# A change to a kernel

A Trainium2 kernel in raw Bass. Each change is traced through the code before it is run; then its result is given, and at the end why.

## The inputs

From the reference program:

~~~python
D_MODEL = 1024
BATCH = 1
SEQ = 256
DEPTH = 2
ATTN_WIDTH = D_MODEL // 2
HEAD_DIM = 64
N_ATTN_HEADS = ATTN_WIDTH // HEAD_DIM
DILATED_PATTERNS = ((128, 1), (512, 4), (2048, 16))
REL_BUCKETS = 32
REL_MAX_DISTANCE = 1024
SSM_WIDTH = D_MODEL - ATTN_WIDTH
SSM_GROUP = 16
SSM_GROUPS = SSM_WIDTH // SSM_GROUP
SSM_STATE = 64
STEP_MIN = 1e-3
STEP_MAX = 1e-1
PEER_HEADS = 8
PEER_KEYS = 128
PEER_EXPERTS = PEER_KEYS * PEER_KEYS
PEER_QUERY_DIM = 128
PEER_TOPK = 16
PEER_CHUNK = 128
EPS = 1e-6
NEG_INF = -1e30
kernel_name = "hybrid_dilated_attn_s5_peer_encoder"
_drawn_inputs = setup_inputs
def setup_inputs(seed: int = 0) -> dict:
    key = jax.random.key(seed)
    ks = jax.random.split(key, 24)
    f32 = jnp.float32
    def nrm(k, shape, scale):
        return jax.random.normal(k, shape, f32) * scale
    mix_in = 3 * ATTN_WIDTH + SSM_WIDTH
    ssm_shape = (DEPTH, 2, SSM_GROUPS, SSM_STATE)
    return {
        "x": nrm(ks[0], (BATCH, SEQ, D_MODEL), 1.0),
        "w_in": nrm(ks[1], (DEPTH, D_MODEL, mix_in), D_MODEL ** -0.5),
        "w_out": nrm(ks[2], (DEPTH, D_MODEL, D_MODEL), D_MODEL ** -0.5),
        "rel_bias": nrm(ks[3], (REL_BUCKETS, N_ATTN_HEADS), 0.5),
        "g_attn": 1.0 + nrm(ks[4], (DEPTH, ATTN_WIDTH), 0.05),
        "g_ssm": 1.0 + nrm(ks[5], (DEPTH, SSM_WIDTH), 0.05),
        "norm_mix": 1.0 + nrm(ks[6], (DEPTH, D_MODEL), 0.05),
        "norm_ffn": 1.0 + nrm(ks[7], (DEPTH, D_MODEL), 0.05),
        "lam_re": -0.5 + nrm(ks[8], ssm_shape, 0.01),
        "lam_im": math.pi * jnp.arange(SSM_STATE, dtype=f32) + nrm(ks[9], ssm_shape, 0.01),
        "log_step": jax.random.uniform(ks[10], (DEPTH, 2, SSM_GROUPS), f32,
                                       minval=math.log(STEP_MIN), maxval=math.log(STEP_MAX)),
        "b_re": nrm(ks[11], (DEPTH, 2, SSM_GROUPS, SSM_STATE, SSM_GROUP), (2 * SSM_GROUP) ** -0.5),
        "b_im": nrm(ks[12], (DEPTH, 2, SSM_GROUPS, SSM_STATE, SSM_GROUP), (2 * SSM_GROUP) ** -0.5),
        "c_re": nrm(ks[13], (DEPTH, 2, SSM_GROUPS, SSM_GROUP, SSM_STATE), (2 * SSM_STATE) ** -0.5),
        "c_im": nrm(ks[14], (DEPTH, 2, SSM_GROUPS, SSM_GROUP, SSM_STATE), (2 * SSM_STATE) ** -0.5),
        "d_skip": nrm(ks[15], (DEPTH, SSM_WIDTH), 1.0),
        "w_glu": nrm(ks[16], (DEPTH, SSM_WIDTH, 2 * SSM_WIDTH), SSM_WIDTH ** -0.5),
        "w_query": nrm(ks[17], (DEPTH, D_MODEL, PEER_HEADS * PEER_QUERY_DIM), D_MODEL ** -0.5),
        "sub_keys": nrm(ks[18], (DEPTH, 2, PEER_HEADS, PEER_KEYS, PEER_QUERY_DIM // 2),
                         (PEER_QUERY_DIM // 2) ** -0.5),
        "expert_u": nrm(ks[19], (DEPTH, PEER_EXPERTS, D_MODEL), D_MODEL ** -0.5),
        "expert_v": nrm(ks[20], (DEPTH, PEER_EXPERTS, D_MODEL), PEER_HEADS ** -0.5),
        "norm_final": 1.0 + nrm(ks[21], (D_MODEL,), 0.05),
    }
def setup_inputs(seed=0):
    import zlib
    import numpy as np
    out = dict(_drawn_inputs(seed))
    spreads = {}
    factors = {}
    for name, (base, spread) in spreads.items():
        noise = np.random.default_rng([zlib.crc32(name.encode()), seed]).standard_normal(out[name].shape)
        drawn = base * np.exp(spread * noise) if base else spread * noise
        out[name] = __import__('jax').numpy.asarray(drawn.astype(out[name].dtype))
    for name, factor in factors.items():
        out[name] = (out[name] * factor).astype(out[name].dtype)
    return out
~~~

## The kernel

This version passes the check below. Parts that the changes do not touch are left out, as marked.

~~~python
import concourse.bass as bass
from concourse import mybir
from contextlib import ExitStack
F32 = mybir.dt.float32
F32R = mybir.dt.float32r
U32 = mybir.dt.uint32
ALU = mybir.AluOpType
ACT = mybir.ActivationFunctionType
AX = mybir.AxisListType
P = 128
D = 1024
S = 256
DEPTH = 2
AW = 512
HD = 64
NH = 8
NQ = 4
DC = D // P
TT = S // P
NT = 8
PAIRS = NT // 2
PH = 8
PK = 128
TOPK = 16
EPS = 1e-6
ROUND = 12582912.0
GRID14 = 768.0
TWO_PI_A = 6.28125
TWO_PI_B = 0.0019353071795864769
INV_TWO_PI = 0.15915494309189535
TWO_PI_BELOW = 6.28318501
HALF_PI = 1.5707963267948966
LOWEST = -3.0e38
NCONST = 3 * P + 32
TOEP = 2 * S
HEAD_UPS = 6
EARLY = HEAD_UPS * PH
AHEAD = 8
HOT = 4
SLOTS = 6
BATCHES = 4
N_BATCH = S // HOT
EARLY_LD = EARLY // 4
U_LD = EARLY // 4 + (PK - EARLY) // 2
# ... lines 45 to 50 stand in the diff
WIDE = PK - WIDE_AT
WIDE_AHEAD = 4
assert HOT * BATCHES * PK == 2 * D
assert EARLY % 8 == 0 and AHEAD == 2 * WIDE_AHEAD and (WIDE - WIDE_AHEAD) % 4 == 0
def encoder(nc, x, w_in, w_out, w_glu, w_query, keys, expert_u, expert_v, rel_bias, gains,
            norm_final, ssm_par, ssm_b, ssm_c, consts, bucket_rows, out):
    ctx = ExitStack()
    with ctx:
        def sb(name, shape, dt=F32):
            return ctx.enter_context(nc.sbuf_tensor(name, shape, dt))
        def sem(name):
            return ctx.enter_context(nc.semaphore(name))
        cst = sb("cst", [P, NCONST])
        ident, antiident, iota = cst[:, 0:P], cst[:, P:2 * P], cst[:, 2 * P:3 * P]
        steps_ab = cst[:, 3 * P:3 * P + 32]
        iota16 = cst[:, 2 * P:2 * P + TOPK]
        gain = sb("gain", [P, 28])
        g_mix, g_ffn, g_cat, d_skip = gain[:, 0:8], gain[:, 8:16], gain[:, 16:24], gain[:, 24:28]
        tiny = sb("tiny", [P, 4])
        eps_c, half_pi_c, one_c = tiny[:, 0:1], tiny[:, 1:2], tiny[:, 2:3]
        apart = sb("apart", [P, HOT, PK])
        fence = sb("fence", [P, 5])
        side = sb("side", [P, 3 * 2 * NT * 32])
        sel_T = side[:, 0:3 * S].rearrange("p (k t) -> p k t", k=3)
        h_hl = sb("h_hl", [P, 2, DC, S], F32R)
        u_hl = [sb(f"u_hl{i}", [P, 2, DC, P], F32R) for i in range(2)]
        v_hl = [sb(f"v_hl{i}", [P, 2, D], F32R) for i in range(2)]
        w_hl = [sb(f"w_hl{i}", [P, 2, S], F32R) for i in range(2)]
        u_raw = [sb(f"u_raw{i}", [P, DC, P]) for i in range(2)]
        v_raw_all = sb("v_raw", [P, 2 * D])
        v_raw = [v_raw_all[:, i * D:(i + 1) * D] for i in range(2)]
        u_all = v_raw_all[:, :].rearrange("p (q r t) -> p q r t", q=NQ, r=2)
        act_w = sb("act_w", [P, 2, S])
        hot1 = [v_raw[b // 2][:, b % 2 * HOT * PK:(b % 2 + 1) * HOT * PK].rearrange("p (j n) -> p j n", j=HOT)
                for b in range(BATCHES)]
        hot1_pair = [v_raw[i].rearrange("p (j n) -> p j n", j=2 * HOT) for i in range(2)]
        hot2 = [rows.rearrange("p r t -> p (r t)").rearrange("p (j n) -> p j n", j=HOT)
                for rows in (w_hl[0][:, :, :], w_hl[1][:, :, :], act_w[:, :, :])]
        hot2.append(side[:, 3 * S:3 * S + HOT * PK].rearrange("p (j n) -> p j n", j=HOT))
        early_hl = [u_hl[0][:, :, :, :], u_hl[1][:, :, :, :]] + [
            v_hl[i][:, :, :].rearrange("p r (k n) -> p r k n", k=DC) for i in range(2)]
        iota_ps_cols = slice(S, S + PK)
        h_raw = v_hl[1][:, :, :].rearrange("p r n -> p (r n)").bitcast(F32).rearrange("p (k t) -> p k t", k=DC)
        early_raw = [u_raw[i][:, :, :].rearrange("p k n -> p (k n)") for i in range(2)] + v_raw
        arena = sb("arena", [P, PK * S])
        gates = arena[:, :].rearrange("p (c t) -> p c t", t=S)
        at = [0]
        def take(words):
            at[0] += words
            assert at[0] <= PK * S
            return arena[:, at[0] - words:at[0]]
        xs_f = take(TT * D)
        xs = xs_f.rearrange("p (a n) -> p a n", a=TT)
        angle = take(NQ * NT * 32).rearrange("p (n j) -> p n j", j=32)
        par = take(3 * 32).rearrange("p (k n) -> p k n", k=3)
        sm = take(24 * 32).rearrange("p (k n) -> p k n", k=24)
# ... lines 107 to 158 left out
        assert big + DC * D + TT * D >= EARLY * S
# ... lines 160 to 196 left out
        ps = ctx.enter_context(nc.psum_tensor("ps", [P, 8, 512], F32))
# ... lines 198 to 278 left out
        s_gmul = sem("s_gmul")
        s_gates = sem("s_gates")
        s_u_ld = [sem(f"s_u_ld{i}") for i in range(2)]
        s_v_ld = [sem(f"s_v_ld{i}") for i in range(2)]
        s_vu_ld = [sem(f"s_vu_ld{i}") for i in range(2)]
        s_uv_ld = [sem(f"s_uv_ld{i}") for i in range(2)]
        s_u_hi = sem("s_u_hi")
        s_v_hi = sem("s_v_hi")
        s_u_lo = sem("s_u_lo")
        s_v_lo = sem("s_v_lo")
        s_u_mm = sem("s_u_mm")
# ... lines 290 to 293 left out
        s_wt = sem("s_wt")
# ... lines 295 to 304 left out
        def _(sp):
# ... lines 306 to 347 left out
            def layer(l, more):
                sp.wait_ge(s_layer, 1 + l)
                with sp.Fori(0, NQ - 1) as q:
# ... lines 351 to 371 left out
                def first_u(k):
                    sp.dma_start(early_raw[k], expert_u[bass.ds(l * PK + k, 1), :, :]
# ... lines 374 to 392 left out
                def next_v(c, s):
                    sp.wait_ge(s_v_lo, l * PK + c - 1)
                    load_v(l, c, v_raw[s], s_v_ld[s])
                def early_v(c, k):
                    load_v(l, c, early_raw[k], s_vu_ld[k] if k < 2 else s_v_ld[k - 2])
                def early_u(c, k):
                    sp.dma_start(early_raw[k], expert_u[bass.ds(l * PK + c, 1), :, :]
# ... lines 400 to 408 left out
                with sp.Fori(0, PH // 2 - 1) as hp:
# ... lines 410 to 413 left out
                for c in range(EARLY, EARLY + FREE_AHEAD + 2):
                    sp.wait_ge(s_u_lo, l * SPLIT + c - (3 if c < EARLY + 2 else 1))
                    load_u(l, c, c % 2)
                    if c == EARLY + 1:
                        sp.wait_ge(s_u_mm, 2 + l * PK + EARLY)
                        sp.dma_start(h_raw, hT).then_inc(s_hraw, 16)
                for c in range(EARLY + FREE_AHEAD + 2, EARLY + AHEAD):
                    sp.wait_ge(s_u_mm, 2 + l * PK + c - 1)
                    load_u(l, c, c % 2)
                for s in range(2):
                    sp.wait_ge(s_u_mm, 2 + l * PK + EARLY + AHEAD - 1 + s)
                    early_v(s, s)
                sp.wait_ge(s_hot_free, 4 + (l + 1) * N_BATCH)
                early_v(2, 2)
                early_v(3, 3)
                with sp.Fori(0, EARLY // 4 - 1) as i:
                    for k in range(4):
                        sp.wait_ge(s_v_lo, l * PK + i * 4 + k + 1)
                        early_v(i * 4 + k + 4, k)
                for s in range(2):
                    sp.wait_ge(s_v_lo, l * PK + EARLY - 3 + s)
                    load_u(l, EARLY + AHEAD + s, s)
                for s in range(2):
                    next_v(EARLY + s, s)
                sp.wait_ge(s_wt, l * PK + PAR_READ)
                load_par(l + 1 if more else l)
                for j in range(8):
                    next_v(EARLY + j + 2, j % 2)
                    if j % 2:
                        next_u(WIDE_AT + 2 + j // 2, j // 2 % 2)
                    if j == 0:
                        sp.wait_ge(s_wt, l * PK + EARLY)
# ... lines 446 to 457 left out
                with sp.Fori(0, (WIDE - WIDE_AHEAD - 2) // 2 - 1) as i:
# ... lines 459 to 465 left out
            with sp.Fori(0, DEPTH - 1) as l:
# ... lines 467 to 474 left out
        def _(pe):
# ... lines 476 to 489 left out
            with pe.Fori(0, DEPTH) as l:
# ... lines 491 to 690 left out
                def up(c, hl, bank, o):
# ... lines 692 to 697 left out
                    m.then_inc(s_u_mm, 1)
                def up_wide(c, hl, bank):
# ... lines 700 to 709 left out
                    high(DC - 1).then_inc(s_u_mm, 1)
# ... lines 711 to 713 left out
                def raw_chunk(n):
                    j, k = divmod(n, DC)
                    j += FREE_AHEAD
                    if k == 0:
                        pe.wait_ge(s_u_ld[j % 2], 16 * (l * U_LD + EARLY_LD + j // 2 + 1))
                        if j == FREE_AHEAD:
                            pe.wait_ge(s_hraw, 16 * (l + 1))
                        if j == 4:
                            pe.wait_ge(s_gelu, 2 + l * PK + EARLY)
# ... lines 723 to 725 left out
                    if k == DC - 1:
                        m.then_inc(s_u_mm, 1)
                def up_ahead(c, j, hl):
                    up(c, hl, AHEAD_BANK[j], AHEAD_HALF[j] * S)
                def down(c, s, first=False, last=False):
                    n = l * PK + c
                    pe.wait_ge(s_v_lo, n + 1)
                    pe.wait_ge(s_wt, n + 1)
                    terms = ((0, 0), (0, 1), (1, 0))
                    for a in range(TT):
                        for j, (wp, vp) in enumerate(terms):
                            for half in range(2):
                                m = pe.matmul(ps[:, 2 * a + half, :], w_hl[s][:, wp, a * P:(a + 1) * P],
                                              v_hl[s][:, vp, half * 512:(half + 1) * 512],
                                              start=(first and j == 0), stop=(last and j == 2))
                    m.then_inc(s_v_mm, 1)
                def query(h, s, nth):
                    pe.wait_ge(s_wq[s], 32 * (l * (PH // 2) + nth + 1))
                    for k in range(DC):
                        m = pe.matmul(ps[:, 6, 0:S], wq_slot[s][:, k, :], hT[:, k, :],
                                      start=(k == 0), stop=(k == DC - 1))
                    m.then_inc(s_q, 1)
                def head_scores(h, s):
                    ih = l * PH + h
                    pe.wait_ge(s_qh, ih + 1)
                    pe.wait_ge(s_sc_sb, 1 + ih)
                    for half in range(2):
                        for a in range(TT):
                            m = pe.matmul(ps[:, half, a * PK:(a + 1) * PK],
                                          qh[half * 64:half * 64 + 64, a * P:(a + 1) * P],
                                          key_slot[half * 64:half * 64 + 64, s, :], start=True, stop=True)
                    m.then_inc(s_sc, 1)
                def head(h, s, following, nth):
                    for j in range(HEAD_UPS):
                        up_early(h * HEAD_UPS + j, (s * HEAD_UPS + j) % 4)
                        if following and j == 2:
                            query(h + 1, 1 - s, nth)
                        if following and j == 4:
                            head_scores(h + 1, 1 - s)
                first_query(1)
                pe.wait_ge(s_hlo, TT * (l + 1))
                head_scores(0, 0)
                with pe.Fori(0, PH // 2 - 1) as hp:
                    head(hp * 2, 0, True, hp)
                    head(hp * 2 + 1, 1, True, hp + 1)
                head(PH - 2, 0, True, PH // 2 - 1)
                head(PH - 1, 1, False, 0)
                up_ahead(EARLY, 0, early_hl[0])
                up_ahead(EARLY + 1, 1, early_hl[1])
                pe.wait_ge(s_sel, l + 1)
                for k in range(3):
                    for a in range(TT):
                        m = pe.transpose(ps[:, 2 + k // 2, (k % 2) * S + a * P:(k % 2) * S + (a + 1) * P],
                                         sel[:, k, a, :, :].rearrange("p h j -> p (h j)"), ident)
                m.then_inc(s_seltr, 1)
                up_ahead(EARLY + 2, 2, early_hl[2])
                pe.wait_ge(s_selT, l + 1)
                chunk = 0
                for t in range(N_BATCH):
                    b, batch = t % BATCHES, l * N_BATCH + t
                    pe.wait_ge(s_gates, batch + 2)
                    pe.wait_ge(s_gated, batch + 1)
                    pe.wait_ge(s_hot2[t % 2], l * (N_BATCH // 2) + t // 2 + 1)
                    for j in range(HOT):
                        m = pe.matmul(ps[:, t % GATE_BANKS, j * P:(j + 1) * P], hot2[t % BATCHES][:, j, :].bitcast(F32),
                                      hot1[b][:, j, :], start=True, stop=True)
                    m.then_inc(s_hot_free, 1)
                    if t % 5 < 4 and chunk < RAW * DC:
                        raw_chunk(chunk)
                        chunk += 1
                assert chunk == RAW * DC
                down(0, 0, first=True)
                down(1, 1)
                with pe.Fori(0, EARLY // 2 - 1) as i:
                    for s in range(2):
                        down(i * 2 + s + 2, s)
                for j in range(AHEAD):
                    c = EARLY + j
                    down(c, j % 2)
                    if j % 2:
                        pe.wait_ge(s_gelu, 2 + l * PK + c + 1)
                        up_wide(WIDE_AT + j // 2, early_hl[j // 2 % 2], AHEAD_BANK[j])
                with pe.Fori(0, (WIDE - WIDE_AHEAD) // 4) as i:
                    for j in range(4):
                        c = i * 4 + j + WIDE_AT
                        down(c, j % 2)
                        pe.wait_ge(s_pre_late, l * WIDE + i * 4 + j + 1)
                        up_wide(c + WIDE_AHEAD, early_hl[j % 2], AHEAD_BANK[2 * j])
                for c in range(PK - WIDE_AHEAD, PK):
                    down(c, c % 2, last=(c == PK - 1))
        @block.scalar
        def _(act):
            AHEAD_BANK = (6, 6, 7, 7, 4, 4, 5, 5)
            AHEAD_HALF = (0, 1, 0, 1, 0, 1, 0, 1)
            def fenced(func=ACT.Copy):
                act.activation(fence[0:1, 0:1], fence[0:1, 1:2], func)
            def table_of(func):
                act.drain()
                act.activation(fence[0:1, 0:1], fence[0:1, 1:2], func)
            def step_sizes(l):
                act.wait_ge(s_par, 16 * (l + 1))
                act.activation(sm[:, 0, :], par[:, 2, :], ACT.Exp).then_inc(s_p1, 1)
            def step_powers(l):
                act.wait_ge(s_p2, l + 1)
                act.activation(sm[:, 3, :], sm[:, 2, :], ACT.Exp)
                act.activation(sm[:, 9, :], sm[:, 7, :], ACT.Sin, scale=TWO_PI_BELOW)
                act.activation(sm[:, 8, :], sm[:, 7, :], ACT.Abs)
                act.drain()
                act.activation(sm[:, 10, :], sm[:, 8, :], ACT.Sin, scale=-TWO_PI_BELOW, bias=half_pi_c)\
                    .then_inc(s_p3, 1)
            act.wait_ge(s_memset, 1)
            step_sizes(0)
            step_powers(0)
            act.wait_ge(s_toep_mm, 1)
            act.activation(toep_sb, ps[0:NH, 0, :], ACT.Copy).then_inc(s_toep_sb, 1)
            act.wait_ge(s_toep_sb, 1)
            act.dma_start(toep_d.ap(), toep_sb).then_inc(s_toep_d, 16)
            def squares(src, n, j, scratch):
                return act.activation(scratch[:, 0:n], src, ACT.Square, accum_out=stat[:, j:j + 1])
            with act.Fori(0, DEPTH) as l:
                table_of(ACT.Sqrt)
                for a in range(TT):
                    act.wait_ge(s_xsum, l * TT + a + 1)
                    act.wait_ge(s_xin, 16 * (a + 1))
                    squares(xs[:, a, :], D, a, turn_f)
                    act.drain()
                    act.activation(stat[:, 2 + a:3 + a], stat[:, a:a + 1], ACT.Sqrt, bias=eps_c,
                                   scale=1.0 / D).then_inc(s_rms, 1)
                table_of(ACT.Sin)
                def angles(g):
                    tiles = slice(g % PAIRS * 2, g % PAIRS * 2 + 2)
# ... lines 857 to 862 left out
                def copy_u(q):
# ... lines 864 to 866 left out
                    for r, src in enumerate((ps[:, 1, S:2 * S], ps[:, 1, S:2 * S][:, ::-1])):
                        m = act.activation(u_all[:, q, r, :], src, ACT.Copy)
                    m.then_inc(s_u_sb, 1)
                def copy_qk(q):
                    act.wait_ge(s_proj, 3 + 3 * (l * NQ + q) + 2)
                    act.activation(qT, ps[:, 1, 0:S], ACT.Copy, scale=HD ** -0.5)
                    act.activation(kT, ps[:, 1, S:2 * S], ACT.Copy).then_inc(s_qk_sb, 1)
                def copy_v(q):
                    act.wait_ge(s_proj, 3 + 3 * (l * NQ + q) + 3)
                    act.wait_ge(s_pv, 1 + l * NQ + q)
                    act.activation(v_sb, ps[:, 1, 0:S].rearrange("p (a n) -> p a n", a=TT), ACT.Copy)\
# ... lines 878 to 885 left out
                def copy_probs(q, head):
                    act.wait_ge(s_ptr, 1 + (l * NQ + q) * 2 + head + 1)
                    act.activation(pT, ps[:, SCORE_BANK[head], :].rearrange("p (s a n) -> p s a n", s=2, a=TT), ACT.Copy)\
# ... lines 889 to 939 left out
                def high_u(c, s, nth):
                    act.wait_ge(s_u_ld[s], 16 * (l * U_LD + nth + 1))
                    act.wait_ge(s_u_mm, 2 + l * PK + c - 1)
                    act.activation(u_hl[s][:, 0, :, :], u_raw[s][:, :, :], ACT.Copy).then_inc(s_u_hi, 1)
                def high_early(c, k, nth, free=True):
                    if k < 2:
                        act.wait_ge(s_u_ld[k], 16 * (l * U_LD + nth + 1))
                    else:
                        act.wait_ge(s_uv_ld[k - 2], 16 * (l * EARLY_LD + nth + 1))
                    if free:
                        act.wait_ge(s_u_mm, 2 + l * PK + c - 3)
                    act.activation(early_hl[k][:, 0, :, :], early_raw[k].rearrange("p (k n) -> p k n", k=DC),
                                   ACT.Copy).then_inc(s_u_hi, 1)
                def high_ahead(j):
                    act.wait_ge(s_u_ld[j % 2], 16 * (l * U_LD + EARLY_LD + j // 2 + 1))
                    act.wait_ge(s_u_mm, 2 + l * PK + EARLY + j - 3)
                    act.activation(early_hl[j % 4][:, 0, :, :], u_raw[j % 2][:, :, :], ACT.Copy).then_inc(s_u_hi, 1)
                act.wait_ge(s_u_mm, 2 + l * PK)
                high_early(0, 0, 0, False)
                high_early(1, 1, 0, False)
                table_of(ACT.Sqrt)
                for a in range(TT):
                    act.wait_ge(s_x1, TT * l + a + 1)
                    squares(xs[:, a, :], D, a, probs_f)
                    act.drain()
                    act.activation(stat[:, 2 + a:3 + a], stat[:, a:a + 1], ACT.Sqrt, bias=eps_c,
                                   scale=1.0 / D).then_inc(s_rms, 1)
                    act.wait_ge(s_hT, (2 * l + 1) * 4 + 2 * a + 2)
                    act.activation(h_hl[:, 0, :, a * P:(a + 1) * P], hT[:, :, a * P:(a + 1) * P], ACT.Copy)\
                        .then_inc(s_hhi, 1)
                def high_v(c, s, raw, signal, nth):
                    act.wait_ge(signal, 16 * nth)
                    act.wait_ge(s_v_mm, 2 + l * PK + c - 1)
                    act.activation(v_hl[s][:, 0, :], raw, ACT.Copy).then_inc(s_v_hi, 1)
                def gelu_early(c, s):
                    act.drain()
                    act.wait_ge(s_u_mm, 2 + l * PK + c + 1)
                    fenced(ACT.Gelu)
                    act.activation(gates[:, bass.ds(c, 1), :].rearrange("p o t -> p (o t)"), ps[:, 4 + s, 0:S],
                                   ACT.Gelu).then_inc(s_gelu, 1)
                def gelu(c, j):
                    n = l * PK + c
                    if j % 2 == 0:
                        act.wait_ge(s_u_mm, 2 + n + 2)
                    act.wait_ge(s_wt, n - 1)
                    o = AHEAD_HALF[j] * S
                    act.activation(act_w[:, j % 2, :], ps[:, AHEAD_BANK[j], o:o + S], ACT.Gelu).then_inc(s_gelu, 1)
                def copy_q(h, bank=6):
                    act.wait_ge(s_q, l * PH + h + 1)
                    act.activation(qh, ps[:, bank, 0:S], ACT.Copy).then_inc(s_qh, 1)
                def copy_scores(h):
                    ih = l * PH + h
                    act.wait_ge(s_sc, 1 + ih + 1)
                    act.wait_ge(s_sc_used, 1 + ih)
                    act.activation(sc, ps[:, 0:2, 0:S].rearrange("p b (a n) -> p b a n", a=TT), ACT.Copy)\
                        .then_inc(s_sc_sb, 1)
                def head(h, s, following, nth, last=False):
                    for j in range(HEAD_UPS):
                        c, k = h * HEAD_UPS + j, s * HEAD_UPS + j
                        if not last or j < HEAD_UPS - 3:
                            high_early(c + 3, (k + 3) % 4, nth + (k + 3) // 4)
                        else:
                            high_ahead(j - HEAD_UPS + 3)
                        gelu_early(c, j % 2)
                        if following and j == 2:
                            copy_q(h + 1)
                        if following and j == 4:
                            copy_scores(h + 1)
                copy_q(0, 1)
                copy_scores(0)
                act.wait_ge(s_spill, 16 * (l + 1))
                high_early(2, 2, 0, False)
                with act.Fori(0, PH // 2 - 1) as hp:
                    head(hp * 2, 0, True, hp * 3)
# ... lines 1014 to 1023 stand in the diff
                    if t > 1:
                        act.wait_ge(s_hot2[1], l * (N_BATCH // 2) + t // 2)
                    for j in range(HOT):
                        o = t * HOT + j
                        act.activation(apart[:, j, :], iota, ACT.Square, scale=-1.0, bias=sel_T[:, 1, o:o + 1])
                def hot_second(t):
                    act.drain()
                    act.wait_ge(s_hot_free, l * N_BATCH + t + 1)
                    act.activation(hot2[t % BATCHES], apart[:, :, :], ACT.Relu, scale=-1.0, bias=one_c)\
                        .then_inc(s_hot2[1], 1)
                act.drain()
                hot_squares(1)
                hot_second(1)
                hot_squares(3)
                for t in range(N_BATCH):
                    if t % 2 == 0 and t + 3 < N_BATCH:
                        hot_second(t + 3)
                    if t % 2 and t + 4 < N_BATCH:
# ... lines 1042 to 1059 stand in the diff
                def late_v(c, s, nth):
                    high_v(c, s, v_raw[s], s_v_ld[s], l * V_LD + EARLY_LD + nth + 1)
                for j in range(AHEAD):
                    if j % 2 == 0:
                        gelu(EARLY + j, j)
                        gelu(EARLY + j + 1, j + 1)
                    late_v(EARLY + j, j % 2, j // 2)
                    if j % 2:
                        high_u(WIDE_AT + j // 2, j // 2 % 2, EARLY_LD + AHEAD // 2 + j // 4)
                    if j == 0:
                        act.wait_ge(s_wt, l * PK + PAR_READ)
                        step_sizes(l + 1)
                    if j == 3:
                        step_powers(l + 1)
                    if j >= AHEAD - 2:
                        gelu_wide(j - AHEAD + 2, j % 2)
                with act.Fori(0, (WIDE - WIDE_AHEAD) // 4) as i:
                    for j in range(4):
                        late_v(i * 4 + j + WIDE_AT, j % 2, i * 2 + j // 2 + AHEAD // 2)
                        high_u(i * 4 + j + WIDE_AT + WIDE_AHEAD, j % 2,
                               i * 2 + j // 2 + EARLY_LD + (AHEAD + WIDE_AHEAD) // 2)
                        gelu_wide(i * 4 + j + 2, j % 2)
                for j in range(WIDE_AHEAD):
                    n = WIDE - WIDE_AHEAD + j
                    late_v(WIDE_AT + n, j % 2, AHEAD // 2 + n // 2)
                    if j < 2:
                        gelu_wide(n + 2, j % 2)
            table_of(ACT.Sqrt)
            act.wait_ge(s_layer, 1 + DEPTH)
            for a in range(TT):
                if a:
                    act.drain()
                squares(xs[:, a, :], D, a, turn_f)
            act.drain()
            act.activation(stat[:, 2:4], stat[:, 0:2], ACT.Sqrt, bias=eps_c, scale=1.0 / D).then_inc(s_rms, 1)
        @block.vector
        def _(dve):
            dve.memset(rel_sb, 1.0).then_inc(s_relones, 1)
            dve.memset(fence[:, :], 0.0)
            dve.memset(eps_c, EPS)
            dve.memset(one_c, 1.0)
            dve.memset(half_pi_c, HALF_PI).then_inc(s_memset, 1)
            dve.sem_inc(s_hot_free, 4)
            dve.sem_inc(s_gates, 4)
            for counter in (s_u_mm, s_v_mm, s_gelu, s_pp, s_drive):
                dve.sem_inc(counter, 2)
            for counter in (s_outc, s_outs):
                dve.sem_inc(counter, SLOTS)
            dve.sem_inc(s_proj, 3)
            dve.sem_inc(s_xsum, TT)
            dve.sem_inc(s_y, 4)
            dve.sem_inc(s_bu, NT)
            for counter in (s_layer, s_qk_sb, s_v_sb, s_attn, s_pT, s_pv, s_ysum, s_yT,
                            s_ptr, s_sc, s_sc_sb, s_sc_used):
                dve.sem_inc(counter, 1)
            def tt(o, a, b, op):
                return dve.tensor_tensor(o, a, b, op)
# ... lines 1117 to 1122 left out
            def step_angles(l):
# ... lines 1124 to 1129 left out
                dve.tensor_scalar(whole, turns, ROUND, ROUND, ALU.add, ALU.subtract)
# ... lines 1131 to 1140 left out
            def fine_angles(part):
                if part == 0:
                    dve.drain()
                    dve.tensor_scalar(sm[:, 11, :], sm[:, 6, :], GRID14, GRID14, ALU.add, ALU.subtract)
                    dve.drain()
                    tt(sm[:, 12, :], sm[:, 6, :], sm[:, 11, :], ALU.subtract)
                    dve.drain()
                    tt(angle, wide(11), ab, ALU.mult)
                if part == 1:
                    dve.drain()
                    dve.tensor_scalar(angle_t, angle, ROUND, ROUND, ALU.add, ALU.subtract)
                    dve.drain()
                    tt(angle, angle, angle_t, ALU.subtract)
# ... lines 1154 to 1162 left out
            def coefficients(l, part):
# ... lines 1164 to 1183 left out
                if part == 2:
                    dve.drain()
                    tt(f_im, f_im, tmp, ALU.subtract)
# ... lines 1187 to 1198 left out
            with dve.Fori(0, DEPTH) as l:
# ... lines 1200 to 1216 left out
                def block_turns(g):
# ... lines 1218 to 1237 left out
                    dve.tensor_scalar(tab[:, 1, tiles, :], turns_ps, ROUND, ROUND, ALU.add, ALU.subtract)
                    dve.drain()
                    tt(tab[:, 0, tiles, :], turns_ps, tab[:, 1, tiles, :], ALU.subtract).then_inc(s_turns, 1)
# ... lines 1241 to 1332 left out
                def low_h(a):
                    dve.wait_ge(s_hhi, TT * l + a + 1)
                    cols = slice(a * P, (a + 1) * P)
                    tt(h_hl[:, 1, :, cols], hT[:, :, cols], h_hl[:, 0, :, cols].bitcast(F32), ALU.subtract)\
# ... lines 1337 to 1367 left out
                    for a, b, v, i in zip(src, spare, vals, idx):
                        dve.max(v[:, 8:16], b)
                    dve.drain()
                    for a, b, v, i in zip(src, spare, vals, idx):
                        m = dve.max_index(i[:, 8:16], v[:, 8:16], b)
                    return m
                with dve.Fori(0, PH) as h:
                    ih = l * PH + h
                    dve.wait_ge(s_sc_sb, 1 + ih + 1)
                    dve.memset(fence[:, 2:3], 0.0)
                    pairs = [(b, a) for b in range(2) for a in range(TT)]
                    top16([sc[:, b, a, :] for b, a in pairs], [sc2[:, b, a, :] for b, a in pairs],
                          [t16[:, b, a, :] for b, a in pairs], [i16u[:, b, a, :] for b, a in pairs])\
                        .then_inc(s_sc_used, 1)
                    dve.drain()
                    dve.tensor_copy(i16, i16u)
                    tt(cand, t16[:, 0, :, :].unsqueeze(3).broadcast_to([P, TT, 16, 16]),
                       t16[:, 1, :, :].unsqueeze(2).broadcast_to([P, TT, 16, 16]), ALU.add)
                    dve.drain()
                    cf = [cand[:, a, :, :].rearrange("p i j -> p (i j)") for a in range(TT)]
                    top16(cf, [cand2[:, a, :] for a in range(TT)], [top[:, a, :] for a in range(TT)],
                          [cu[:, a, :] for a in range(TT)])
                    dve.drain()
                    dve.tensor_scalar(rank_u[:, 0, :, :], cu, 4, None, ALU.logical_shift_right)
                    dve.tensor_scalar(rank_u[:, 1, :, :], cu, 15, None, ALU.bitwise_and)
                    tt(sel[:, 2, :, bass.ds(h, 1), :].rearrange("p a o j -> p a (o j)"), top,
                       top[:, :, 0:1].broadcast_to([P, TT, TOPK]), ALU.subtract)
                    dve.drain()
                    dve.tensor_copy(rank, rank_u)
                    dve.drain()
                    tt(pick_r, rank_f.unsqueeze(2).broadcast_to([P, 4 * TOPK, TOPK]), over(iota16, 4 * TOPK), ALU.is_equal)
                    dve.drain()
                    for b in range(2):
                        tt(pick[:, b, :, :, :], pick[:, b, :, :, :],
                           i16[:, b, :, :].unsqueeze(2).broadcast_to([P, TT, TOPK, TOPK]), ALU.mult)
                    dve.drain()
                    for b in range(2):
                        dve.tensor_reduce(sel[:, b, :, bass.ds(h, 1), :].rearrange("p a o j -> p a (o j)"),
                                          pick[:, b, :, :, :], AX.X, ALU.add)
                    dve.drain()
                dve.memset(fence[:, 2:3], 0.0).then_inc(s_topd, 1)
                dve.wait_ge(s_gexp, l + 1)
                dve.tensor_reduce(gsum, sel[:, 2, :, :, :], AX.X, ALU.add)
                dve.drain()
                dve.reciprocal(gsum, gsum)
                dve.drain()
                tt(sel[:, 2, :, :, :], sel[:, 2, :, :, :], gsum.unsqueeze(3).broadcast_to([P, TT, PH, TOPK]),
                   ALU.mult).then_inc(s_sel, 1)
                def hot_firsts(t):
                    dve.wait_ge(s_hot_free, l * N_BATCH + t + 2)
                    tt(hot1_pair[t % BATCHES // 2], ps[:, 3, iota_ps_cols].unsqueeze(1).broadcast_to([P, 2 * HOT, PK]),
                       sel_T[:, 0, t * HOT:(t + 2) * HOT].unsqueeze(2).broadcast_to([P, 2 * HOT, PK]),
                       ALU.is_equal).then_inc(s_hot1, 2)
                def hot_second(t):
                    if t % 2 == 0:
                        dve.wait_ge(s_hot_free, l * N_BATCH + t + 1)
# ... lines 1424 to 1429 stand in the diff
                    tt(place, place, ps[:, t % GATE_BANKS, :].rearrange("p (t c) -> p c t", c=PK)[:, 0:EARLY, :],
                       ALU.mult).then_inc(s_gmul, 1)
                dve.wait_ge(s_selT, l + 1)
                hot_firsts(0)
                hot_second(0)
                hot_second(1)
                dve.wait_ge(s_gelu, 2 + l * PK + EARLY)
                for t in range(N_BATCH):
                    if t + 2 < N_BATCH:
                        if t % 2 == 0:
# ... lines 1440 to 1449 stand in the diff
                        .then_inc(s_u_lo, 1)
                def weights_early(c, s):
                    dve.wait_ge(s_v_mm, 2 + l * PK + c - 1)
                    g = gates[:, bass.ds(c, 1), :].rearrange("p o t -> p (o t)")
                    dve.tensor_scalar(w_hl[s][:, 0, :], g, 1.0, None, ALU.mult)
                    dve.drain()
                    tt(w_hl[s][:, 1, :], g, w_hl[s][:, 0, :].bitcast(F32), ALU.subtract).then_inc(s_wt, 1)
                def weights(c, s):
                    n = l * PK + c
                    dve.wait_ge(s_gelu, 2 + n + 1)
                    dve.wait_ge(s_v_mm, 2 + n - 1)
                    g = gates[:, bass.ds(c, 1), :].rearrange("p o t -> p (o t)")
                    tt(w_hl[s][:, 0, :], act_w[:, s, :], g, ALU.mult)
                    tt(act_w[:, s, :], act_w[:, s, :], g, ALU.mult)
                    dve.drain()
# ... lines 1465 to 1474 stand in the diff
                    dve.wait_ge(s_wt, l * PK + WIDE_AT + n - 1)
                    dve.wait_ge(s_u_mm, 2 + l * PK + WIDE_AT + n + 1)
                    dve.tensor_reduce(act_w[:, s, :], ps[:, bank, :].rearrange("p (r t) -> p t r", r=2), AX.X, ALU.add)                        .then_inc(s_pre_late, 1)
                for j in range(AHEAD):
                    weights(EARLY + j, j % 2)
                    low_v(EARLY + j, j % 2, v_raw[j % 2])
                    if j % 2:
                        low_u(WIDE_AT + j // 2, j // 2 % 2)
                    if j >= AHEAD - 2:
                        pre_wide(j - AHEAD + 2, j % 2, WIDE_BANK[j - AHEAD + 2])
                    if j == 1:
                        step_angles(l + 1)
                    if j in (2, 3, 4, 5):
                        fine_angles(j - 2)
                    if j in (5, 6, 7):
                        coefficients(l + 1, j - 5)
                with dve.Fori(0, (WIDE - WIDE_AHEAD) // 4) as i:
                    for j in range(4):
                        c = i * 4 + j + WIDE_AT
                        weights(c, j % 2)
                        low_v(c, j % 2, v_raw[j % 2])
                        low_u(c + WIDE_AHEAD, j % 2)
                        pre_wide(i * 4 + j + 2, j % 2, WIDE_BANK[(j + 2) % 4])
                for j in range(WIDE_AHEAD):
                    n = WIDE - WIDE_AHEAD + j
                    weights(WIDE_AT + n, j % 2)
                    low_v(WIDE_AT + n, j % 2, v_raw[j % 2])
                    if j < 2:
                        pre_wide(n + 2, j % 2, WIDE_BANK[(n + 2) % 4])
                dve.wait_ge(s_v_mm, 2 + (l + 1) * PK)
                dve.wait_ge(s_xback, 16 * (l + 1))
                dve.wait_ge(s_c, 2 * (l + 2))
                for a in range(TT):
                    for half in range(2):
                        o = xs[:, a, half * 512:(half + 1) * 512]
                        m = tt(o, o, ps[:, 2 * a + half, :], ALU.add)
                        if half and a + 1 < TT:
                            m.then_inc(s_xsum, 1)
                m.then_inc(s_xsum, 1)
                dve.wait_ge(s_xsum, (l + 2) * TT)
                dve.memset(fence[:, 2:3], 0.0).then_inc(s_layer, 1)
            dve.wait_ge(s_rms, 6 * DEPTH + 1)
            dve.reciprocal(stat[:, 4:6], stat[:, 2:4])
            dve.wait_ge(s_gfin, 16)
            dve.drain()
            for a in range(TT):
                m = dve.scalar_tensor_tensor(xn[:, a, :], xs[:, a, :], stat[:, 4 + a:5 + a], gfin,
                                             ALU.mult, ALU.mult)
            m.then_inc(s_fin, 1)
        @block.gpsimd
        def _(pool):
            def tt(o, a, b, op):
                return pool.tensor_tensor(o, a, b, op)
            def low_early(l, c, k):
                pool.wait_ge(s_u_hi, l * SPLIT + c + 1)
                tt(early_hl[k][:, 1, :, :], early_raw[k].rearrange("p (k n) -> p k n", k=DC),
                   early_hl[k][:, 0, :, :].bitcast(F32), ALU.subtract).then_inc(s_u_lo, 1)
            def low_ahead(l, j):
                pool.wait_ge(s_u_hi, l * SPLIT + EARLY + j + 1)
                tt(early_hl[j % 4][:, 1, :, :], u_raw[j % 2][:, :, :],
                   early_hl[j % 4][:, 0, :, :].bitcast(F32), ALU.subtract).then_inc(s_u_lo, 1)
            def c_terms(l, raw, tmp):
# ... lines 1537 to 1539 left out
                for half in range(2):
# ... lines 1541 to 1543 left out
                    cre, cim, c = raw[:, tiles, 0, :], raw[:, tiles, 1, :], c_half[half]
# ... lines 1545 to 1548 left out
                    tt(c[:, 0, :, :], tmp[:, 0, :, :], tmp[:, 1, :, :], ALU.subtract)
                    tt(c[:, 1, :, :], tmp[:, 1, :, :], tmp[:, 0, :, :], ALU.subtract)
# ... lines 1551 to 1558 left out
            with pool.Fori(0, DEPTH) as l:
                def drives(q, n):
# ... lines 1561 to 1563 left out
                    tt(z[:, 1, :], z[:, 1, :], turn2[:, s, 0, :], ALU.subtract).then_inc(s_drive, 1)
# ... lines 1565 to 1580 left out
                with pool.Fori(0, EARLY_LD) as i:
# ... lines 1582 to 1586 left out
                for t in range(N_BATCH):
                    pool.wait_ge(s_hot1, l * N_BATCH + t + 1)
# ... lines 1589 to 1658 left out
~~~

## The check

Each version is built for the chip and then run in the instruction-level simulator with its race detector on. The run must end, and the outputs must be finite and agree with the reference within bounds. A version can fail by a data race, a semaphore race, a deadlock, NaN or inf, wrong values, a read of memory that it has not written, or a refusal by the build. The simulator fills memory that was never written with NaN and refuses most reads of bytes that still belong to an earlier tile.

## Change 1, to the kernel above

~~~diff
--- before.py
+++ after.py
@@ -45,6 +45,7 @@
 GATE_BANKS = 3
 FREE_AHEAD = 3
 RAW = AHEAD - FREE_AHEAD
+V_SPLIT_AT = N_BATCH - 3
 SPLIT = PK - RAW
 V_LD = EARLY_LD + (PK - EARLY) // 2
 WIDE_AT = EARLY + AHEAD
@@ -1014,10 +1015,11 @@
                     head(hp * 2 + 1, 1, True, hp * 3)
                 head(PH - 2, 0, True, 3 * PH // 2 - 3)
                 head(PH - 1, 1, False, 3 * PH // 2 - 3, last=True)
+                act.activation(ps[:, 3, iota_ps_cols], iota, ACT.Copy)
+                act.drain()
                 act.wait_ge(s_topd, l + 1)
                 act.activation(sel[:, 2, :, :, :], sel[:, 2, :, :, :], ACT.Exp).then_inc(s_gexp, 1)
                 act.wait_ge(s_seltr, l + 1)
-                act.activation(ps[:, 3, iota_ps_cols], iota, ACT.Copy)
                 act.activation(sel_T[:, 0:2, :], ps[:, 2, :].rearrange("p (k t) -> p k t", k=2), ACT.Copy)
                 act.activation(sel_T[:, 2, :], ps[:, 3, 0:S], ACT.Copy).then_inc(s_selT, 1)
                 def hot_squares(t):
@@ -1042,18 +1044,24 @@
                         hot_squares(t + 4)
                     if t == 0:
                         act.wait_ge(s_hraw, 16 * (l + 1))
+                    if t == V_SPLIT_AT:
+                        act.wait_ge(s_u_mm, 2 + l * PK + EARLY + AHEAD)
+                    if V_SPLIT_AT <= t < V_SPLIT_AT + 2:
+                        k = t - V_SPLIT_AT
+                        high_v(k, k, early_raw[k], s_vu_ld[k], l * EARLY_LD + 1)
                     act.wait_ge(s_gmul, l * N_BATCH + t + 1)
                     act.activation(gates[:, EARLY:PK, t * HOT:(t + 1) * HOT],
                                    ps[:, t % GATE_BANKS, :].rearrange("p (t c) -> p c t", c=PK)[:, EARLY:PK, :],
                                    ACT.Copy).then_inc(s_gates, 1)
                 act.wait_ge(s_hot_free, 4 + (l + 1) * N_BATCH)
-                act.wait_ge(s_u_mm, 2 + l * PK + EARLY + AHEAD)
-                with act.Fori(0, EARLY // 4) as i:
+                for k in (2, 3):
+                    high_v(k, k % 2, early_raw[k], s_v_ld[k - 2], l * V_LD + 1)
+                with act.Fori(0, EARLY // 4 - 1) as i:
                     for k in range(4):
                         if k < 2:
-                            high_v(i * 4 + k, k % 2, early_raw[k], s_vu_ld[k], l * EARLY_LD + i + 1)
+                            high_v(i * 4 + k + 4, k % 2, early_raw[k], s_vu_ld[k], l * EARLY_LD + i + 2)
                         else:
-                            high_v(i * 4 + k, k % 2, early_raw[k], s_v_ld[k - 2], l * V_LD + i + 1)
+                            high_v(i * 4 + k + 4, k % 2, early_raw[k], s_v_ld[k - 2], l * V_LD + i + 2)
                 def gelu_wide(n, s):
                     act.wait_ge(s_pre_late, l * WIDE + n + 1)
                     act.activation(act_w[:, s, :], act_w[:, s, :], ACT.Gelu).then_inc(s_gelu, 1)
@@ -1424,6 +1432,10 @@
                         tt(hot2[t % BATCHES], ps[:, 3, iota_ps_cols].unsqueeze(1).broadcast_to([P, HOT, PK]),
                            sel_T[:, 1, t * HOT:(t + 1) * HOT].unsqueeze(2).broadcast_to([P, HOT, PK]),
                            ALU.is_equal).then_inc(s_hot2[0], 1)
+                def low_v(c, s, raw):
+                    dve.wait_ge(s_v_hi, l * PK + c + 1)
+                    tt(v_hl[s][:, 1, :], raw, v_hl[s][:, 0, :].bitcast(F32), ALU.subtract)\
+                        .then_inc(s_v_lo, 1)
                 def gate_early(t):
                     dve.wait_ge(s_hot_free, BATCHES + l * N_BATCH + t + 1)
                     place = gates[:, 0:EARLY, t * HOT:(t + 1) * HOT]
@@ -1440,10 +1452,8 @@
                             hot_firsts(t + 2)
                         hot_second(t + 2)
                     gate_early(t)
-                def low_v(c, s, raw):
-                    dve.wait_ge(s_v_hi, l * PK + c + 1)
-                    tt(v_hl[s][:, 1, :], raw, v_hl[s][:, 0, :].bitcast(F32), ALU.subtract)\
-                        .then_inc(s_v_lo, 1)
+                    if t == N_BATCH - 3:
+                        low_v(0, 0, early_raw[0])
                 def low_u(c, s):
                     dve.wait_ge(s_u_hi, l * SPLIT + c - RAW + 1)
                     tt(u_hl[s][:, 1, :, :], u_raw[s][:, :, :], u_hl[s][:, 0, :, :].bitcast(F32), ALU.subtract)\
@@ -1465,10 +1475,14 @@
                     tt(w_hl[s][:, 1, :], act_w[:, s, :], w_hl[s][:, 0, :].bitcast(F32), ALU.subtract)\
                         .then_inc(s_wt, 1)
                 dve.drain()
-                with dve.Fori(0, EARLY // 4) as i:
+                for k in range(4):
+                    weights_early(k, k % 2)
+                    if k:
+                        low_v(k, k % 2, early_raw[k])
+                with dve.Fori(0, EARLY // 4 - 1) as i:
                     for k in range(4):
-                        weights_early(i * 4 + k, k % 2)
-                        low_v(i * 4 + k, k % 2, early_raw[k])
+                        weights_early(i * 4 + k + 4, k % 2)
+                        low_v(i * 4 + k + 4, k % 2, early_raw[k])
                 dve.wait_ge(s_gates, 4 + (l + 1) * N_BATCH)
                 dve.memset(fence[:, 2:3], 0.0)
                 def pre_wide(n, s, bank):
~~~

### Trace

1. The hunks in order.
   - `V_SPLIT_AT = N_BATCH - 3` is added, which is 61 because N_BATCH = 256/4 = 64.
   - ACT: the iota copy into `ps[:, 3, iota_ps_cols]` (bank 3, columns 256:384) moves ahead of `s_topd`, followed by a drain.
   - ACT gate loop: a wait on `s_u_mm` at t=61; `high_v(0)` at t=61 and `high_v(1)` at t=62, which write `v_hl[0]` and `v_hl[1]` and increment `s_v_hi`, all before the gate copy of the same t.
   - ACT after the loop: the `s_u_mm` wait is gone, `high_v(2)` and `high_v(3)` are peeled, and the Fori has 11 trips from chunk 4.
   - DVE: `low_v` is defined earlier and `low_v(0)` is issued after `gate_early(61)`.
   - DVE: the first four `weights_early` are peeled, with `low_v` for k=1..3, then 11 trips from chunk 4.

2. Iota copy: can PE transposes into bank 3 collide with it? PE waits `s_sel`. DVE raises that after `s_gexp`, and ACT raises `s_gexp` after the iota copy and its drain. So the copy finishes before the transposes into columns 0:256. Those transposes are fp32 in 0:256 only. The Trainium skill's PSUM page says that a first write clears has_written bits but leaves data outside its output, so the iota bytes survive. DVE reads them after `s_selT`, which follows on ACT. The earlier printed bank 3 uses are the previous layer's `down` and the `xs` add, both behind `s_layer`. The attention uses are partly in lines left out, but ACT has since consumed PE and DVE increments from the last heads, and both queues are in order. This closes.

3. `high_v(0)` at t=61: are `v_hl[0]`, `v_hl[1]` and `u_raw` free? `early_hl[2]` is `v_hl[0]`, last read by `up_ahead(EARLY + 2, 2, early_hl[2])`. `h_raw` lies in `v_hl[1]` and is read by the raw chunks. RAW*DC = 40 chunks are issued at t%5<4, so the last is at t=48. The wait `s_u_mm >= 2 + l*PK + 56` counts 48 early, 3 ahead and 5 raw chunks, so all of those readers have finished. The wait is met by PE at t=48, well before PE needs ACT's copy 61. No deadlock.

4. Load counts. SP issues `early_v(0,0)` and `early_v(1,1)` when `s_u_mm` reaches 2+55 and 2+56, before its `s_hot_free` wait, so ACT at t=61 does not depend on a later event. `s_vu_ld[k] >= 16*(l*12+1)` is the first load of the layer. `s_v_ld` uses `l*V_LD+1` for chunks 2 and 3, which SP loads after `s_hot_free` is full. In the loop, chunk i*4+k+4 uses i+2. At i=0 chunk 4 is load 2; at i=5 chunk 24 is load 7; at i=10 chunk 44 is load 12. These agree with SP, whose 11 trips load chunks 4..47.

5. `s_v_hi` and `s_v_lo` order. ACT gives 0,1,2,3,4..47 in order. DVE gives low 0 at t=61, then 1,2,3, then 4..47. `low_v(0)` waits `s_v_hi >= l*PK+1`. ACT reaches `high_v(0)` after copy 60, which needs `s_gmul` of t=60, already given. No cycle. `high_v(2)` waits `s_v_mm >= 2+l*PK+1`, that is, down(0) done. down(0) needs `low_v(0)` and `weights_early(0)`, both reachable without `high_v(2)`.

6. Which waits protect the gate banks from `down(0)`? `down` writes `ps[:, 2 * a + half, :]`, banks 0,1,2,3. The gate products lie in banks t%3: t=61 in bank 1, t=62 in bank 2, t=63 in bank 0. ACT reads columns EARLY:PK of each with the copy after `s_gmul`. Before the change `high_v(0)` stood after all 64 copies on ACT, so `s_v_hi` → `low_v(0)` → `s_v_lo` carried the end of copy 63 to `down(0)`. Now `high_v(0)` stands before copy 61, and that chain carries only copies 0..60.

7. Does another wait carry copies 61..63 to PE? In the hot loop PE waits `s_gates >= batch + 2`. At t=63, l=0 this is 65; with the initial 4 it means 61 copies, t=0..60. `down(0)` follows with only `s_v_lo >= n+1` and `s_wt >= n+1`. The lines between the loop and `down(0,0,first=True)` are printed and contain only the assert.

8. Does `s_wt` carry it? `weights_early(0)` waits `s_v_mm >= 2+l*PK-1`, met already. It follows `gate_early(63)`, which waits `s_hot_free`, a PE increment. DVE's own reads of the banks are therefore covered. DVE's `s_gates` wait, `4 + (l + 1) * N_BATCH`, stands after all of the early weights. Between `low_v(0)` and `s_wt` number one DVE takes nothing further from ACT, since `low_v(1)` follows `weights_early(1)`. The printed `s_gated` and `s_hot2` waits belong to matmul 63, which precedes copy 63. `hot_second(63)` on ACT was issued at t=60.

9. Concrete run, l=0. DVE increments `s_gmul` to 64 and goes on to `weights_early(0)`. ACT may still have copies 61 and 62 and the 1024-element `high_v(1)` in front of copy 63. `s_wt` becomes 1 and `s_v_lo` is already 1, so PE starts `down(0)`, writing bank 0 while nothing has ordered ACT's read of bank 0. Banks 1 and 2 stand the same way against copies 61 and 62. The PSUM page states that a TensorE write and a ScalarE read in one bank and quadrant need a semaphore between them. The likely durations are close, but no order exists on any schedule.

10. Remaining places. `w_hl[0]` is also `hot2[0]`; `gate_early(63)` has waited for the last hot matmul, so it is free. `weights_early` reads gates 0:EARLY while ACT writes EARLY:PK, which are disjoint. `low_v(0)` reads `u_raw[0]`, and SP reloads it only after `s_v_lo` 1. The new operands are fp32 or float32r, in SBUF, and of shapes already in use.

11. Weighing: the counts, reloads and iota move hold. The moved `high_v(0)` removes the only chain from ACT's last three gate copies to PE's first `down`. A race report on banks 0 to 2 between `down(0)` and those copies is the forecast, ahead of any value error.

Verdict before the run: it fails with a data race (chance of passing: 7 in 100).

### Result

The version failed with a data race.

~~~text
PsumBankConflict: PSUM bank conflict (core 0): PE WRITE(ps) and the earlier Activation READ(ps) both use PSUM bank 0, partitions 0-31, and nothing orders them: the earlier instruction is Activation instruction #527 and engine PE is only synchronized with Activation instructions through #523.
Prior Instruction I-5586 : ACT Activation wait:S[s_gmul]>=R[Activation_tmp_5560] out=[dt.float32@arena_set+12540:[[32768, 128], [256, 80], [1, 4]]] in=[dt.float32@ps_set+48:[[4096, 128], [1, 80], [128, 4]], 0, 1, 0] func=ActivationFunctionType.Copy  update:S[s_gates]++1
Current Instruction I-3518 :  PE Matmult wait:S[s_wt]>=R[PE_tmp_3514] out=[dt.float32@ps_set:[[4096, 128], [1, 512]]] in=[dt.float32r@v_hl0_set:[[2048, 128], [1, 512]], dt.float32r@w_hl0_set:[[512, 128], [1, 128]]] start_tensor_calc=True stop_tensor_calc=False tile_size=(128, 128) tile_position=(0, 0) 
~~~

## Trying a fix

Step 7 found it. ACT #527 is copy 63: arena offset 12540 = 48*256 + 63*4, read from bank 0. `down(0)`'s first Matmult writes there, while PE is synchronized with ACT only through #523. PE needs the full `s_gates` count of the layer first.

~~~diff
--- before.py
+++ after.py
@@ -796,4 +796,5 @@
                         chunk += 1
                 assert chunk == RAW * DC
+                pe.wait_ge(s_gates, 4 + (l + 1) * N_BATCH)
                 down(0, 0, first=True)
                 down(1, 1)
~~~

The count 4 + (l + 1) * N_BATCH is reached only by copy 63, so `down(0)` and every later `down` follow ACT's reads of banks 0 to 2. No cycle arises: copies 61 to 63 need `s_gmul`, the last hot matmul, `high_v(0)` and `high_v(1)`, all independent of `down(0)`. The early V split stays in place. The remaining risk is a second fault that the report hid, in the moved V work or the next layer. Chance of passing: 90 in 100.

The patched version passed the check.

The pass confirms that the full `s_gates` count orders the layer's gate copies before `down(0)`; the patched version was not run on a chip. The patch cures the fault. It gives up only a start of `down(0)` before copies that read banks it writes, and keeps the early `high_v(0)`, `high_v(1)` and `low_v(0)`. No hunk of the change was tested alone.

## Why change 1 failed

The Trainium skill's PSUM page decides the case: a TensorE write and a ScalarE read in one bank and quadrant need an order. Before the change `high_v(0)` stood behind all 64 copies, so its signal, passed on through `low_v(0)`, protected the banks.

A chip would be exposed too: on overlap the page gives `PSUM_COLLISION` and wrong reads, and a late copy would take `down` sums as gates. How often they overlap was not run.

The trace in hindsight. The forecast of a race was right. Steps 6 and 7 decided it, and both hold. Step 9's "The likely durations are close" is a guess and carries nothing. Step 2's list of earlier printed bank 3 uses is short: the previous layer's iota copy, its transposes and the reads of both are printed too, and all of them come before that layer's `xs` add, so its conclusion stands. Step 2 also touched left-out attention lines; the patched version's pass, with the iota move in place, settles that doubt for the simulator only. The same pass supports the load counts of step 4 and the order of step 5. The pairs on banks 1 and 2 that step 9 adds are not in the message, but the same wait orders them.

To carry over. When a signalling instruction is moved ahead of other work on its engine, list which engines learned only through that signal that this work was finished. Here, count whether the consumer still waits for the last three PSUM reads before its first write to those banks.
